# A change to a kernel

A Trainium2 kernel in raw Bass. Each change is traced through the code before it is run; then its result is given, and at the end why.

## The inputs

From the reference program:

~~~python
D_MODEL = 1024
BATCH = 1
SEQ = 256
DEPTH = 1
DEC_BATCH = 8
DEC_SEQ = 1
PAST_LEN = 1024
PAGE_SIZE = 128
HEAD_DIM = 64
NSA_HEADS = 8
NSA_GROUPS = 2
NSA_HPG = NSA_HEADS // NSA_GROUPS
CMP_BLK = 32
CMP_STRIDE = 16
SEL_BLK = 64
N_SEL = 16
WINDOW = 512
MOBA_HEADS = 8
MOBA_BLK = 256
MOBA_TOPK = 3
N_BUCKETS = 32
MAX_DISTANCE = 1024
PEER_HEADS = 8
PEER_N_KEYS = 128
PEER_HALF = 128
PEER_TOPK = 16
N_EXPERTS = PEER_N_KEYS * PEER_N_KEYS
NSA_QB = 64
MOBA_QB = 16
PEER_BLK = 256
DN_ALPHA = (2 * DEPTH) ** 0.25
DN_BETA = (8 * DEPTH) ** -0.25
LN_EPS = 1e-5
NEG = -1e30
SPLIT_SIZES = (NSA_HEADS * HEAD_DIM, 4 * NSA_GROUPS * HEAD_DIM, 2 * NSA_GROUPS * HEAD_DIM,
               3 * NSA_HEADS, MOBA_HEADS * HEAD_DIM, 2 * MOBA_HEADS * HEAD_DIM, 2 * D_MODEL)
N_IN = sum(SPLIT_SIZES)
kernel_name = 'hybrid_nsa_moba_peer_step'
_drawn_inputs = setup_inputs
def setup_inputs(seed: int = 0) -> dict:
    key = jax.random.key(seed)
    ks = jax.random.split(key, 24)
    f32 = jnp.float32
    n_pages = PAST_LEN // PAGE_SIZE
    n_pool = (DEC_BATCH * n_pages * 5) // 4
    win_len = min(WINDOW, PAST_LEN)
    def nrm(k, shape, scale):
        return jax.random.normal(k, shape, f32) * scale
    page_table = jax.random.permutation(ks[5], n_pool)[:DEC_BATCH * n_pages].reshape(DEC_BATCH, n_pages).astype(jnp.int32)
    return {
        'x_prompt': nrm(ks[0], (BATCH, SEQ, D_MODEL), 1.0),
        'x_sample': nrm(ks[1], (DEC_BATCH, DEC_SEQ, D_MODEL), 1.0),
        'cache_nsa': nrm(ks[2], (DEPTH, n_pool, PAGE_SIZE, 4, NSA_GROUPS, HEAD_DIM), 1.0),
        'cache_moba': nrm(ks[3], (DEPTH, n_pool, PAGE_SIZE, 2, MOBA_HEADS, HEAD_DIM), 1.0),
        'state_nsa_win': nrm(ks[4], (DEPTH, DEC_BATCH, win_len, 2, NSA_GROUPS, HEAD_DIM), 1.0),
        'page_table': page_table,
        'w_in': nrm(ks[6], (DEPTH, D_MODEL, N_IN), D_MODEL ** -0.5),
        'nsa_cmp_pe': nrm(ks[7], (DEPTH, 2, CMP_BLK, HEAD_DIM), 0.02),
        'nsa_cmp_w': nrm(ks[8], (DEPTH, 2, CMP_BLK, HEAD_DIM, HEAD_DIM), (CMP_BLK * HEAD_DIM) ** -0.5),
        'w_branch_a': nrm(ks[9], (DEPTH, NSA_HEADS * HEAD_DIM, D_MODEL), (NSA_HEADS * HEAD_DIM) ** -0.5),
        'w_branch_b': nrm(ks[10], (DEPTH, MOBA_HEADS * HEAD_DIM, D_MODEL), (MOBA_HEADS * HEAD_DIM) ** -0.5),
        'w_out': nrm(ks[11], (DEPTH, D_MODEL, D_MODEL), DN_BETA * D_MODEL ** -0.5),
        'ln1_g': 1.0 + nrm(ks[12], (DEPTH, D_MODEL), 0.02),
        'ln1_b': nrm(ks[13], (DEPTH, D_MODEL), 0.02),
        'peer_wq': nrm(ks[14], (DEPTH, D_MODEL, PEER_HEADS * 2 * PEER_HALF), D_MODEL ** -0.5),
        'peer_keys': nrm(ks[15], (DEPTH, PEER_HEADS, 2, PEER_N_KEYS, PEER_HALF), PEER_HALF ** -0.5),
        'peer_u': nrm(ks[16], (DEPTH, N_EXPERTS, D_MODEL), D_MODEL ** -0.5),
        'peer_v': nrm(ks[17], (DEPTH, N_EXPERTS, D_MODEL), DN_BETA),
        'ln2_g': 1.0 + nrm(ks[18], (DEPTH, D_MODEL), 0.02),
        'ln2_b': nrm(ks[19], (DEPTH, D_MODEL), 0.02),
        'rel_bias': nrm(ks[20], (N_BUCKETS, NSA_HEADS + MOBA_HEADS), 0.5),
    }
def setup_inputs(seed=0):
    import zlib
    import numpy as np
    out = dict(_drawn_inputs(seed))
    spreads = {}
    factors = {'nsa_cmp_pe': 3.829, 'ln2_g': 2.91, 'ln2_b': 2.842}
    for name, (base, spread) in spreads.items():
        noise = np.random.default_rng([zlib.crc32(name.encode()), seed]).standard_normal(out[name].shape)
        drawn = base * np.exp(spread * noise) if base else spread * noise
        out[name] = jnp.asarray(drawn.astype(out[name].dtype))
    for name, factor in factors.items():
        out[name] = (out[name] * factor).astype(out[name].dtype)
    return out
~~~

## The kernel

This version passes the check below. Parts that the changes do not touch are left out, as marked.

~~~python
import math
from contextlib import ExitStack
import concourse.bass as bass
from concourse import mybir
F32 = mybir.dt.float32
U32 = mybir.dt.uint32
I32 = mybir.dt.int32
ALU = mybir.AluOpType
ACT = mybir.ActivationFunctionType
AXX = mybir.AxisListType.X
P = 128
D = 1024
KD = D // P
TP = 256
NB = 8
T = TP + NB
HD = 64
# ... lines 18 to 27 left out
ROWS = NB * 8
TOPK = 16
NH = 8
# ... lines 31 to 35 left out
W_MRG = W_CONV + 2
W_BRANCH = W_MRG + 16
W_OUT = W_BRANCH + 8
W_Q = W_OUT + 8
NW = W_Q + 16
RING = 8
# ... lines 42 to 53 stand in the diff
C_HM = C_MASKC + 2
C_GSUM = C_HM + 8
C_SELB = C_GSUM + ROWS
C_IDX = C_SELB + 8
C_DIAG = C_IDX + 16
# ... lines 59 to 63 left out
C_KRED = C_B24 + 3
NCONST = C_KRED + 8
def ring_slots():
    slots, before, loads, last, count = [], [], [], {}, {}
    for n in range(NW):
        slot = n % RING if n < W_MRG else (n - W_MRG) % PGRING if n < W_BRANCH else (n - W_BRANCH + PGRING) % RING
        if n >= W_BRANCH and n - W_BRANCH < RING and slot >= PGRING:
            last[slot] = None
        slots.append(slot)
        before.append(last.get(slot))
        last[slot] = n
        count[slot] = count.get(slot, 0) + 1
        loads.append(count[slot])
# ... lines 77 to 83 stand in the diff
    def __call__(self, ins):
        self.off += 1
        ins.then_inc(self.sem, 1)
        self.eng.wait_ge(self.sem, self.base + self.off)
    def loose(self, ins):
        self.off += 1
        ins.then_inc(self.sem, 1)
    def settle(self):
        self.eng.wait_ge(self.sem, self.base + self.off)
    def enter(self, i, per, first=0):
        self.start, self.per = self.base + self.off, per
        self.base, self.off = i * per + (self.start - first * per), 0
    def leave(self, turns):
        assert self.off == self.per, (self.off, self.per)
        self.base, self.off = 0, self.start + turns * self.per
def hybrid_layer(nc, a):
    ctx = ExitStack()
    with ctx:
        def sb(name, shape, dt=F32):
            return ctx.enter_context(nc.sbuf_tensor(name, shape, dt))
        def sem(name):
            return ctx.enter_context(nc.semaphore(name))
        cst = sb("cst", [P, NCONST])
        x_n = sb("x_n", [P, 3, D])
# ... lines 108 to 111 left out
        big = sb("big", [P, 16384])
        pg_r = sb("pg_r", [P, NPG * PGW])
        ps = ctx.enter_context(nc.psum_tensor("ps", [P, 8, 512], F32))
# ... lines 115 to 177 left out
        scores = feat_r[:, 0:6144]
        keysT = feat_r[:, 6144:8192].rearrange("p (n k) -> p n k", n=16)
        h_rep = feat_r[:, 8192:9216]
        kv_flat = kv_n[:, :, :, :].rearrange("p t n c -> p (t n c)")
        diag = kv_flat[:, 0:2048].rearrange("p (g s k) -> p g s k", g=GROUPS, s=UNROLL)
        qT2 = kv_flat[:, 2048:2048 + 2 * T].rearrange("p (r t) -> p r t", r=2)
        rest = kv_flat[:, 2576:2832].rearrange("p (c k) -> p c k", c=2)
        cand = kv_flat[:, 2832:3088]
        oneh = kv_flat[:, 3088:3344]
        val = kv_flat[:, 3344:3376].rearrange("p (c k) -> p c k", c=2)
        idu = kv_flat[:, 3376:3408].bitcast(U32).rearrange("p (c k) -> p c k", c=2)
        idf = kv_flat[:, 3408:3440].rearrange("p (c k) -> p c k", c=2)
        fpos = kv_flat[:, 3440:3456].bitcast(U32)
        fi = kv_flat[:, 3456:3472].bitcast(U32)
        fif = kv_flat[:, 3472:3488]
        ea = kv_flat[:, 3488:3504]
        eb = kv_flat[:, 3504:3520]
        best = kv_flat[:, 3520:3552].rearrange("p (c k) -> p c k", c=2)
        bexp = kv_flat[:, 3552:3584].rearrange("p (c k) -> p c k", c=2)
        gsum = sb("gsum", [P, 2])
        nbest = sb("nbest", [P, 2])
        alpha_id = qa_r[:, 0:P]
# ... lines 200 to 218 stand in the diff
        w_used = sem("w_used")
        brev_mm, brev_sb, bscr_out, bias_in = (
            sem(n) for n in ("brev_mm", "brev_sb", "bscr_out", "bias_in"))
        proj_sb, gates_sb = sem("proj_sb"), sem("gates_sb")
        kvt_mm, kvt_v, kvt_a = sem("kvt_mm"), sem("kvt_v"), sem("kvt_a")
        ct_in, kcx_sb, comp_sb, vct_mm, vct_sb = (
            sem(n) for n in ("ct_in", "kcx_sb", "comp_sb", "vct_mm", "vct_sb"))
        qza_sb, qzb_sb, qk_mm, s_sb_, mx_sb, exp_sb, tp_mm, pt_v, pt_a, pv_mm, o_sb = (
            sem(n) for n in ("qza_sb", "qzb_sb", "qk_mm", "s_sb", "mx_sb", "exp_sb", "tp_mm", "pt_v", "pt_a", "pv_mm", "o_sb"))
        qz_zero = sem("qz_zero")
        oT_mm, oT_v = sem("oT_mm"), sem("oT_v")
        winpg_in = sem("winpg_in")
        kv_in = [sem("kv_in0"), sem("kv_in1")]
        kv_used = [sem("kv_used0"), sem("kv_used1")]
        vp_in, vp_used, vd_used = ([sem(f"{nm}{q}") for q in range(4)] for nm in ("vp_in", "vp_used", "vd_used"))
        biasd_mm, biasd_sb, qbd_sb, ez_sb, sd_mm = (
            sem(n) for n in ("biasd_mm", "biasd_sb", "qbd_sb", "ez_sb", "sd_mm"))
        dmax_sb, dexp_sb, imp_rd, imp_mm, pd_sb, pdt_mm, pdt_sb, pnew_mm, pnz_sb = (
            sem(n) for n in ("dmax_sb", "dexp_sb", "imp_rd", "imp_mm", "pd_sb", "pdt_mm", "pdt_sb", "pnew_mm", "pnz_sb"))
        od_mm, od_sb, oc_mm, oTd_sb = (sem(n) for n in ("od_mm", "od_sb", "oc_mm", "oTd_sb"))
        m_sb, mix_sb, ln_in, h_sb, hT_mm, hT_sb = (
            sem(n) for n in ("m_sb", "mix_sb", "ln_in", "h_sb", "hT_mm", "hT_sb"))
        keys_in, q_sb, sc_mm, sc_sb = (sem(n) for n in ("keys_in", "q_sb", "sc_mm", "sc_sb"))
# ... lines 242 to 250 stand in the diff
        mgate_sb, mixt_mm, mixt_sb, kev_sb = (sem(n) for n in ("mgate_sb", "mixt_mm", "mixt_sb", "kev_sb"))
        MRG_BANK = [(3, 4)[i % 2] if i < 8 else i % 2 for i in range(16)]
        EXP_AFTER = (1, 2, 2, 2)
        out_w, out_kv, out_y = sem("out_w"), sem("out_kv"), sem("out_y")
        dve_own, pool_own, act_own = sem("dve_own"), sem("pool_own"), sem("act_own")
# ... lines 256 to 260 left out
        def load_values(eng, places, go):
            for half in range(2):
                eng.wait_ge(kv_used[half], NB)
            with eng.Fori(0, NB) as b:
                for q in places:
                    page = [eng.value_load(ptab[0:1, bass.ds(b * NPG + (2 * q + g), 1)], min_val=0, max_val=79) for g in range(2)]
                    eng.wait_ge(vd_used[q], b + 1)
                    eng.sem_inc(go, 1)
                    eng.wait_ge(vp_used[q], b + 1)
                    eng.sem_inc(go, 1)
                    for g in range(2):
                        eng.dma_start(pages[:, 2 * q + g:2 * q + g + 1, :],
                                      a["pack_kv"][1, bass.ds(page[g], 1), :, :].rearrange("a p c -> p a c")).then_inc(vp_in[q], 16)
        @block.sync
        def _(sp):
# ... lines 276 to 280 left out
            sp.dma_start(cst[:, :], a["consts"]).then_inc(cst_in, 16)
# ... lines 282 to 298 left out
            def load_chunk(which, b, first_page, buf, uses):
                if uses is not None:
                    sp.wait_ge(kv_used[buf], uses)
                for g in range(4):
                    page = sp.value_load(ptab[0:1, bass.ds(b * NPG + (first_page + g), 1)], min_val=0, max_val=79)
                    sp.dma_start(pages[:, buf * 4 + g:buf * 4 + g + 1, :],
                                 a["pack_kv"][which, bass.ds(page, 1), :, :].rearrange("a p c -> p a c")).then_inc(kv_in[buf], 16)
# ... lines 306 to 325 left out
            sp.dma_start(x_n[:, 0:2, :], a["x_prompt"].rearrange("(t p) d -> p t d", p=P)).then_inc(x_in, 16)
            sp.dma_start(x_n[0:NB, 2, :], a["x_sample"]).then_inc(x_in, 16)
            for i, nm in enumerate(("ln1_g", "ln1_b", "ln2_g", "ln2_b")):
                sp.wait_ge(w_used, W_BRANCH)
                sp.dma_start(ln_rows[:, i, :], a[nm].broadcast_to([P, D])).then_inc(ln_in, 16)
# ... lines 331 to 334 left out
            sp.dma_start(keysT, a["keysT"]).then_inc(keys_in, 16)
            for n in range(W_Q, NW):
                weight(n)
            sp.wait_ge(h_sb, 3)
# ... lines 339 to 355 stand in the diff
            sp.dma_start(a["y_sample"], x_n[0:NB, 2, :]).then_inc(out_y, 16)
            sp.wait_ge(out_y, 48)
            sp.wait_ge(out_w, 16)
            sp.wait_ge(out_kv, 16 * 9)
        @block.gpsimd
        def _(pool):
# ... lines 362 to 364 left out
            with pool.Fori(0, NB * NPG) as g:
                page = pool.value_load(ptab[0:1, bass.ds(g, 1)], min_val=0, max_val=79)
                pool.dma_start(big[:, :].rearrange("p (g k) -> p g k", k=2 * PAGE)[:, bass.ds(g, 1), :],
                               a["pack_cmp"][bass.ds(page, 1), :, :].rearrange("a p k -> p a k")).then_inc(ct_in, 16)
            pool.wait_ge(brev_sb, 1)
            pool.dma_start(bias_scr, brev[:, :].unsqueeze(1).broadcast_to([16, P, 384])).then_inc(bscr_out, 16)
# ... lines 371 to 380 left out
            def stage_q(j, first):
                for m, tile in ((0, T_QA), (1, T_QB)):
# ... lines 383 to 385 left out
                    for r in range(2):
                        pool.tensor_copy(qz[r * HD:(r + 1) * HD, m:m + 1, r, :],
                                         feat[r * HD:(r + 1) * HD, bass.ds(j + tile, 1), 0:TP]).then_inc(done, 1)
# ... lines 389 to 396 left out
            for r in range(2):
                rows = slice(r * HD, (r + 1) * HD)
                for j in range(NPAIR):
                    st = j * 66 + r
                    own(pool.tensor_scalar(qm[rows, st:st + 264 * 7 + 1:264], feat[rows, T_QB + j, TP:T], SCALE, None, ALU.mult))
                    st = j + 4 * r
                    own(pool.tensor_scalar(qa_r[rows, st:st + 72 * 7 + 1:72], feat[rows, T_QA + j, TP:T], SCALE, None, ALU.mult))
            own.settle()
            pool.engine_nop().then_inc(qbd_sb, 1)
# ... lines 406 to 449 stand in the diff
            nc.scalar.copy(brev[:, :], ps[0:16, 0, 0:384]).then_inc(brev_sb, 1)
            act.sem_inc(proj_sb, 2)
            with act.Fori(0, T_MRG // 2) as i:
                for j in range(2):
                    act.wait_ge(w_used, i * 2 + (j + 1))
                    nc.scalar.copy(feat[:, bass.ds(i * 2 + j, 1), :], ps[:, j:j + 1, 0:T]).then_inc(proj_sb, 1)
# ... lines 456 to 465 left out
            for g in range(1, 12, 2):
                act.wait_ge(kvt_mm, g + 1)
                n = 4 if g % 4 < 3 else 2
                src = ps[:, 2 + g % 2, 0:n * P].rearrange("p (n c) -> p n c", c=P)
                dst = (kv_n[:, g // 4, (g % 4) * 4:(g % 4) * 4 + n, :] if g < 8
                       else smp_n[:, (g % 4) * 4:(g % 4) * 4 + n, :])
                nc.scalar.copy(dst, src if g < 8 else src[0:NB]).then_inc(kvt_a, 1)
# ... lines 473 to 482 left out
            for c in range(2):
                act.wait_ge(w_used, W_CONV + c + 1)
                for g in range(2):
                    src, dst = slice((1 - g) * HD, (2 - g) * HD), slice(g * HD, (g + 1) * HD)
                    lo = 1 - g
                    nc.scalar.copy(other_p[dst, c, :], ps[src, 1 + c, 18 * g + lo:18 * g + lo + 17]).then_inc(csh_sb, 1)
                    nc.scalar.copy(other[dst, c, :, :], ps[src, 4 + 2 * c + g, :].rearrange("p (b n) -> p b n", b=NB)[:, :, lo:lo + NCMP_D]
                                   ).then_inc(csh_sb, 1)
            def exps(u, s):
                act.wait_ge(mx_sb, u + 1)
                w = NCMP_P if s == 0 else None
                for t in range(2):
                    for r in range(2):
# ... lines 496 to 501 left out
                        nc.scalar.activation(v, v, ACT.Exp, bias=small[:, 8 * (s % 2) + i:8 * (s % 2) + i + 1],
                                             accum_out=small[:, 8 * (s % 2) + 4 + i:8 * (s % 2) + 5 + i]).then_inc(exp_sb, 1)
            def turn(u, s):
# ... lines 505 to 525 left out
            for i, v in enumerate((pc, pm, psl, pw)):
# ... lines 527 to 530 left out
                nc.scalar.activation(v, v, ACT.Exp, bias=small[0:ROWS, 32 + i:33 + i],
                                     accum_out=small[0:ROWS, 36 + i:37 + i]).then_inc(dexp_sb, 1)
# ... lines 533 to 553 left out
            for tt in (0, 2):
                act.wait_ge(hT_mm, tt + 1)
                r = P if tt < 2 else NB
                for k in range(KD):
                    nc.scalar.activation(xT[:, k, tt * P:tt * P + r], ps[:, (2, 4, 6)[tt] + k // 4, (k % 4) * P:(k % 4) * P + r], ACT.Identity,
                                         bias=lnT[:, 1, k:k + 1], scale=lnT[:, 0, k:k + 1]).then_inc(hT_sb, 1)
# ... lines 560 to 563 left out
                nc.scalar.copy(qT2[:, n % 2, :], ps[:, n % 2, 0:T]).then_inc(q_sb, 1)
            def keep_scores(n):
                act.wait_ge(sc_mm, n + 1)
                nc.scalar.copy(scores.rearrange("p (t n k) -> p t n k", t=3, n=16)[:, 0:2, n, :],
# ... lines 568 to 579 stand in the diff
                act.wait_ge(gel_sb, g + 1)
                for s in range(UNROLL):
                    own.loose(nc.scalar.activation(wts[:, q, s:s + 1], weight_of(s), ACT.Copy, scale=gel[:, q, s:s + 1]))
                own.settle()
                for s in range(UNROLL):
                    out, src = (diag[:, q, s, 0:NB], cst[:, C_KRED:C_KRED + NB]) if sample else (diag[:, q, s, :], ident)
# ... lines 586 to 598 stand in the diff
                    own.enter(h, GROUPS * UNROLL, lo)
                    for q in range(GROUPS):
                        head_group(tt, h, q)
                own.leave(hi - lo)
# ... lines 603 to 606 left out
            for n in range(2, AHEAD):
                query(n)
                if n > 2:
# ... lines 610 to 617 stand in the diff
            heads(0, 3, 7)
            for q in range(GROUPS):
                head_group(0, 7, q)
            for q in range(GROUPS):
                head_group(1, 0, q)
            deviation(0)
            heads(1, 1, 7)
# ... lines 625 to 632 stand in the diff
        def _(pe):
            mm, tp = nc.tensor.matmul, nc.tensor.transpose
            pe.wait_ge(tab_in, 32)
# ... lines 636 to 693 left out
            def scores(u, j, s):
# ... lines 695 to 744 left out
            def decode_scores(c):
                half, b = divmod(c, NB)
# ... lines 747 to 895 left out
            def key_scores(n):
                pe.wait_ge(q_sb, n + 1)
                if n >= 2:
                    pe.wait_ge(sc_sb, 2 * (n - 1))
# ... lines 900 to 911 left out
            def residual(tt):
                for c in range(2):
                    if tt < 2:
                        mm(ps[:, 4 + 2 * tt + c, :], alpha_id, x_n[:, tt, c * 512:(c + 1) * 512], start=True, stop=False)
                    else:
# ... lines 917 to 931 stand in the diff
            key_scores(0)
            key_scores(1)
            for n in range(2, AHEAD):
                query(n)
                if n > 2:
                    key_scores(n - 1)
# ... lines 938 to 945 stand in the diff
                    key_scores(AHEAD + g - 1)
            pe.wait_ge(q_sb, 16)
            residual(2)
            for tt, first in ((0, 3), (1, 0)):
                with pe.Fori(first, 7) as h:
                    for q in range(GROUPS):
# ... lines 952 to 958 stand in the diff
            own = Chain(dve, dve_own)
            v = nc.vector
            TT, TS, STT = v.tensor_tensor, v.tensor_scalar, v.scalar_tensor_tensor
            for q in range(4):
                dve.sem_inc(vd_used[q], 1)
                dve.sem_inc(vp_used[q], 1)
            own.loose(v.memset(ez[:, :, :], 0.0))
            dve.wait_ge(bscr_out, 16)
            for g in range(0, 12, 2):
                dve.wait_ge(kvt_mm, g + 1)
                n = 4
                src = ps[:, 2 + g % 2, 0:n * P].rearrange("p (n c) -> p n c", c=P)
                dst = (kv_n[:, g // 4, (g % 4) * 4:(g % 4) * 4 + n, :] if g < 8 else smp_n[:, (g % 4) * 4:(g % 4) * 4 + n, :])
                v.tensor_copy(dst, src if g < 8 else src[0:NB]).then_inc(kvt_v, 1)
# ... lines 973 to 992 left out
            for c in range(2):
                dve.wait_ge(csh_sb, 4 * (c + 1))
                half = [slice(g * HD, (g + 1) * HD) for g in range(2)]
# ... lines 996 to 998 left out
                for g in range(2):
                    dst = (kc_dk[:, :], vc_dT)[c].rearrange("p (b n) -> p b n", b=NB)
                    STT(dst[half[g]], ps[half[g], 4 + 2 * c + g, :].rearrange("p (b n) -> p b n", b=NB)[:, :, g:g + NCMP_D],
                        kc_p[half[g], c, 16:17], other[half[g], c, :, :], ALU.add, ALU.add).then_inc(comp_sb, 1)
# ... lines 1003 to 1011 left out
            def add_bias(u, j, s):
# ... lines 1013 to 1017 left out
                if s == 0:
# ... lines 1019 to 1023 left out
                    v.tensor_reduce(mx, buf[:, 0:60].rearrange("p (i n) -> p i n", i=4), AXX, ALU.max, negate=True).then_inc(mx_sb, 1)
                    v.engine_nop().then_inc(s_sb_, 1)
                else:
# ... lines 1027 to 1034 left out
                    v.tensor_reduce(mx[:, 0:2], buf[:, 512:768].rearrange("p (i n) -> p i n", i=2), AXX, ALU.max, negate=True).then_inc(mx_sb, 1)
                    v.engine_nop().then_inc(s_sb_, 1)
            def weigh(u, j, s):
# ... lines 1038 to 1057 left out
                src = ps[:, 4, 0:256].rearrange("p (t r d) -> p t r d", t=2, r=2)
# ... lines 1059 to 1157 left out
            TT(pnz[:, :, :], sm[0:NB, 96:120].unsqueeze(1).broadcast_to([NB, NB, 24]),
               cst[0:NB, C_DIAG:C_DIAG + 8].unsqueeze(2).broadcast_to([NB, NB, 24]), ALU.mult).then_inc(pnz_sb, 1)
            first_head = PE_COLS // HD
            def weigh_pages(b):
                for half in range(2):
                    for q in (2 * half, 2 * half + 1):
                        dve.wait_ge(vp_in[q], 32 * (b + 1))
                        TT(vprod[:, 2 * (q % 2):2 * (q % 2) + 2, :].rearrange("p g (h d) -> p g h d", d=HD),
                           pages[:, 2 * q:2 * q + 2, PE_COLS:512].rearrange("p g (h d) -> p g h d", d=HD),
                           pTm[:, 2 * q:2 * q + 2, b * 8 + first_head:b * 8 + 8].unsqueeze(3).broadcast_to([P, 2, 8 - first_head, HD]),
                           ALU.mult).then_inc(vd_used[q], 1)
# ... lines 1169 to 1177 left out
            def own_columns(b):
# ... lines 1179 to 1182 left out
                TT(sel_m[:, b % 2, :], ps[0:NB, 4 + 2 * (b % 2), :], cst[0:NB, C_MM:C_MM + 512], ALU.mult).then_inc(od_sb, 1)
# ... lines 1184 to 1190 left out
            for n in range(8):
# ... lines 1192 to 1196 left out
                TT(mT[:, n, :], mT[:, n, :], mtmp[:, 0:T], ALU.add).then_inc(m_sb, 1)
# ... lines 1198 to 1204 left out
            for n in range(8):
# ... lines 1206 to 1208 left out
                STT(x_n[0:NB, 2, cols], x_n[0:NB, 2, cols], ALPHA, ps[0:NB, 2 + n % 2, 2 * P:3 * P], ALU.mult, ALU.add).then_inc(mix_sb, 1)
# ... lines 1210 to 1217 left out
            TS(dev1[:, 1, :], mean_var[:, :, 1], EPS, None, ALU.add).then_inc(var_sb, 1)
            dve.wait_ge(std_sb, 1)
            own(v.reciprocal(dev1[:, 1, :], dev1[:, 0, :]))
            for tt in range(3):
                r = P if tt < 2 else NB
                TS(x_n[0:r, tt, :], x_n[0:r, tt, :], mean_var[0:r, tt, 0:1], dev1[0:r, 1, tt:tt + 1], ALU.subtract, ALU.mult).then_inc(nrm_sb, 1)
            dve.wait_ge(ln_in, 80)
            dve.wait_ge(hT_mm, 2)
            for k in range(KD):
                TS(xT[:, k, P:TP], ps[:, 4 + k // 4, (k % 4) * P:(k % 4 + 1) * P], lnT[:, 0, k:k + 1], lnT[:, 1, k:k + 1], ALU.mult, ALU.add).then_inc(hT_sb, 1)
# ... lines 1228 to 1243 left out
            def layer_norm(tt, g, done, src=None):
                r = P if tt < 2 else NB
                xr = x_n[0:r, tt, :]
                src = xr if src is None else src
                own.loose(v.bn_stats(stats[0:r, 0:6], src[:, 0:512]))
                own.loose(v.bn_stats(stats[0:r, 6:12], src[:, 512:1024]))
                own.settle()
                own(v.bn_aggr(stats[0:r, 12:14], stats[0:r, 0:12].rearrange("p (a b) -> p a b", a=2)))
                TS(stats[0:r, 14:15], stats[0:r, 13:14], EPS, None, ALU.add).then_inc(var_sb, 1)
                dve.wait_ge(std_sb, norms[0] + 1)
                norms[0] += 1
                own(v.reciprocal(stats[0:r, 14:15], stats[0:r, 15:16]))
# ... lines 1256 to 1267 stand in the diff
                    own.settle()
                    carry()
# ... lines 1270 to 1312 stand in the diff
                dve.sem_inc(nm_sb, 1)
            def dot(g, q, turn, hrow):
# ... lines 1315 to 1363 stand in the diff
    "y_prompt": (TP, D), "y_sample": (NB, D), "nsa_prompt": (TP, 512), "moba_prompt": (TP, 1024),
    "win_prompt": (TP, 256), "nsa_sample": (NB, 512), "moba_sample": (NB, 1024), "win_sample": (NB, 512, 256),
}
OUT_NAMES = list(OUT_SHAPES)
# ... lines 1368 to 1372 left out
def shape_constants(np):
    def one_hot(dist):
        flat = np.asarray(dist).reshape(-1)
        oh = np.zeros((33, flat.size), np.float32)
        rows = np.where(flat < 0, 32, bucket(np, np.maximum(flat, 0)))
        oh[rows, np.arange(flat.size)] = 1.0
# ... lines 1379 to 1402 left out
def kernel(**inputs):
# ... lines 1404 to 1437 left out
    tab_ext = np.concatenate([rb_p, np.full((1, 16), NEG, np.float32)], axis=0)
    tab_dec = np.stack([np.tile(rb[:, 0:8], (1, NB)), np.tile(rb[:, 8:16], (1, NB))], axis=1)
    onehot, consts = shape_constants(np)
    keysT = i["peer_keys"][0].reshape(16, P, P).transpose(2, 0, 1)
    arrays = {
        "tab_ext": tab_ext, "tab_dec": tab_dec, "onehot": onehot, "consts": consts,
        "xT": x_all.T.reshape(KD, P, T).transpose(1, 0, 2).reshape(P, KD * T),
        "x_prompt": i["x_prompt"][0], "x_sample": i["x_sample"][:, 0], "wall": wall,
        "win_state": win.reshape(NB, 512, 256), "page_table": i["page_table"].reshape(1, NB * NPG),
        "pack_cmp": pack_cmp, "pack_kv": np.stack([pack_k, pack_v]), "win_kT": win_kT, "win_vr": win_vr,
# ... lines 1448 to 1454 stand in the diff
    for name, v in arrays.items():
        v = np.ascontiguousarray(v)
        feeds[name] = v
        aps[name] = nc.dram_tensor(name, v.shape, mybir.dt.from_np(v.dtype), kind="ExternalInput").ap()
    for name, shape in OUT_SHAPES.items():
        aps[name] = nc.dram_tensor(name, shape, F32, kind="ExternalOutput").ap()
    hybrid_layer(nc, aps)
    r = run(nc, [feeds], core_ids=[0]).results[0]
    return (
        r["y_prompt"].reshape(1, TP, D), r["y_sample"].reshape(NB, 1, D),
# ... lines 1465 to 1468 left out
~~~

## The check

Each version is built for the chip and then run in the instruction-level simulator with its race detector on. The run must end, and the outputs must be finite and agree with the reference within bounds. A version can fail by a data race, a semaphore race, a deadlock, NaN or inf, wrong values, a read of memory that it has not written, or a refusal by the build. The simulator fills memory that was never written with NaN and refuses most reads of bytes that still belong to an earlier tile.

## Change 1, to the kernel above

~~~diff
--- before.py
+++ after.py
@@ -42,12 +42,14 @@
 PGRING = 3
 PGW = 640
 PE_COLS = 1 * P
-UNROLL = 4
-GROUPS = 4
+UNROLL = 2
+GROUPS = 8
 HEAD_T = 2
+SLOTS = 8
+TURN_G = SLOTS // UNROLL
 TURN0 = (0, P // 8, P // 4)
 TURNS = P // 4 + 1
-AHEAD = 16 + 2 - 3 * GROUPS
+AHEAD = 16 + 2 - 3 * 4
 C_ID = 0
 C_ONE = C_ID + P
 C_MASKC = C_ONE + P
@@ -77,7 +79,11 @@
     return slots, before, loads
 W_SLOT, W_BEFORE, W_LOADS = ring_slots()
 def found(tt, h):
-    return h + 1 if tt == 0 else h * 2 + (NH + 1)
+    if tt == 0:
+        return h + 1
+    return NH + 1 if isinstance(h, int) and h == 0 else h + (NH + 2)
+FOUND_S = NH + 2
+ROWS_S = NB * NH
 class Chain:
     def __init__(self, eng, sem):
         self.eng, self.sem, self.base, self.off = eng, sem, 0, 0
@@ -200,19 +206,18 @@
         ln_rows = pg_r[:, 0:4096].rearrange("p (n d) -> p n d", n=4)
         gk = sb("gk", [P, 3, P])
         eidx = sb("eidx", [P, 3, P], U32)
-        idx_u = sb("idx_u", [P, 2, UNROLL], U32)
-        idx_v = sb("idx_v", [P, 2, UNROLL], U32)
+        idx_r = sb("idx_r", [P, 2, SLOTS], U32)
         dots = sb("dots", [P, GROUPS, UNROLL])
         gel = sb("gel", [P, GROUPS, UNROLL])
         wts = sb("wts", [P, GROUPS, UNROLL])
         gk_s = sb("gk_s", [P, 8])
         eidx_s = sb("eidx_s", [P, 8], U32)
-        u_rows = big[:, 0:8192].rearrange("p (s d) -> p s d", s=8)
-        v_rows = big[:, 8192:16384].rearrange("p (s d) -> p s d", s=8)
+        uv_rows = big[:, :].rearrange("p (s c) -> p s c", s=SLOTS)
         bias_scr = nc.dram_tensor("bias_scr", (16, P, 384), F32).ap()
         h_scr = nc.dram_tensor("h_scr", (NB, D), F32).ap()
         g_scr = nc.dram_tensor("g_scr", (NB, P), F32).ap()
         e_scr = nc.dram_tensor("e_scr", (NB, P), U32).ap()
+        s_scr = nc.dram_tensor("s_scr", (NB, NH * 256), F32).ap()
         cst_in, tab_in, oh_in, pt_in, xT_in, x_in = (sem(n) for n in ("cst_in", "tab_in", "oh_in", "pt_in", "xT_in", "x_in"))
         pe_in = sem("pe_in")
         w_in = [sem(f"w_in{i}") for i in range(RING)]
@@ -242,9 +247,9 @@
         fsub_sb, gexp_sb, e_sb, hs_out, gs_out, es_out, hrep_in, gks_in, eis_in = (
             sem(n) for n in ("fsub_sb", "gexp_sb", "e_sb", "hs_out", "gs_out", "es_out", "hrep_in", "gks_in", "eis_in"))
         idx_st, idx_go = sem("idx_st"), sem("idx_go")
-        u_in = [sem(f"u_in{i}") for i in range(8)]
-        v_in = [sem(f"v_in{i}") for i in range(8)]
-        u_used, v_used, gel_sb = sem("u_used"), sem("v_used"), sem("gel_sb")
+        uv_in = [sem(f"uv_in{i}") for i in range(SLOTS)]
+        dot_sb, v_used, gel_sb = sem("dot_sb"), sem("v_used"), sem("gel_sb")
+        ss_out, ss_in = sem("ss_out"), sem("ss_in")
         diag_sb, nm_sb, y_sb, dve_go = sem("diag_sb"), sem("nm_sb"), sem("y_sb"), sem("dve_go")
         nrm_sb, csh_sb, sp_go, pool_go = sem("nrm_sb"), sem("csh_sb"), sem("sp_go"), sem("pool_go")
         var_sb, std_sb = sem("var_sb"), sem("std_sb")
@@ -339,17 +344,21 @@
             sp.dma_start(h_scr, x_n[0:NB, 2, :]).then_inc(hs_out, 16)
             sp.wait_ge(hs_out, 16)
             sp.dma_start(h_rep, h_scr.unsqueeze(1).broadcast_to([NB, TOPK, D])).then_inc(hrep_in, 16)
-            sp.wait_ge(y_sb, 1)
-            sp.dma_start(a["y_prompt"][0:P, :], x_n[:, 0, :]).then_inc(out_y, 16)
-            sp.wait_ge(nm_sb, 3 * NH)
-            sp.dma_start(g_scr, gk[0:NB, 2, :]).then_inc(gs_out, 16)
-            sp.dma_start(e_scr, eidx[0:NB, 2, :]).then_inc(es_out, 16)
+            sp.wait_ge(sc_sb, 32)
+            sp.dma_start(s_scr, scores[0:NB, 4096:6144]).then_inc(ss_out, 16)
+            sp.wait_ge(ss_out, 16)
+            sp.dma_start(scores[0:ROWS_S, 4096:4352], s_scr.rearrange("b (h k) -> (b h) k", h=NH)).then_inc(ss_in, 16)
+            sp.wait_ge(nm_sb, FOUND_S)
+            sp.dma_start(g_scr.rearrange("b (h k) -> (b h) k", h=NH), gk[0:ROWS_S, 2, 0:TOPK]).then_inc(gs_out, 16)
+            sp.dma_start(e_scr.rearrange("b (h k) -> (b h) k", h=NH), eidx[0:ROWS_S, 2, 0:TOPK]).then_inc(es_out, 16)
             sp.wait_ge(gs_out, 16)
             sp.wait_ge(es_out, 16)
             with nc.allow_non_contiguous_dma(reason="a small re-layout"):
                 for h in range(NH):
                     sp.dma_start(gk_s[:, h:h + 1], g_scr.rearrange("n (h k) -> n k h", h=NH)[:, :, h:h + 1]).then_inc(gks_in, 16)
                     sp.dma_start(eidx_s[:, h:h + 1], e_scr.rearrange("n (h k) -> n k h", h=NH)[:, :, h:h + 1]).then_inc(eis_in, 16)
+            sp.wait_ge(y_sb, 1)
+            sp.dma_start(a["y_prompt"][0:P, :], x_n[:, 0, :]).then_inc(out_y, 16)
             sp.wait_ge(y_sb, 2)
             sp.dma_start(a["y_prompt"][P:TP, :], x_n[:, 1, :]).then_inc(out_y, 16)
             sp.wait_ge(y_sb, 3)
@@ -406,44 +415,30 @@
             with pool.Fori(1, NPAIR) as j:
                 stage_q(j, False)
             load_values(pool, (1, 3), pool_go)
-            def fetch(kind, half, turn, idx_ap, count):
-                if not (isinstance(turn, int) and turn == 0):
-                    pool.wait_ge((u_used, v_used)[kind], turn * 8 + (4 * half - 4))
-                    pool.sem_inc(idx_go, 1)
-                staged = (idx_u, idx_v)[kind]
-                pool.tensor_copy(staged[:, half, :], idx_ap).then_inc(idx_st, 1)
-                pool.wait_ge(idx_st, count)
+            def fetch_turn(turn, half, idx_ap):
+                zero = isinstance(turn, int) and turn == 0
+                pool.tensor_copy(idx_r[:, half, :], idx_ap).then_inc(idx_st, 1)
+                pool.wait_ge(idx_st, turn + 1)
                 pool.sem_inc(idx_go, 1)
-                table, slots, landed = ((a["peer_u"], u_rows, u_in), (a["peer_v"], v_rows, v_in))[kind]
-                for s in range(UNROLL):
-                    slot = half * UNROLL + s
-                    off = bass.IndirectOffsetOnAxis(ap=staged[:, half, s:s + 1], axis=0)
-                    pool.indirect_dma_start(slots[:, slot, :], None, table, off).then_inc(landed[slot], 16)
-            def fetch_turn(turn, at, src, before):
-                zero = isinstance(turn, int) and turn == 0
-                c = 1 if zero else turn * 4
-                fetch(0, 0, turn, src(at), c)
-                if not zero:
-                    fetch(1, 1, turn + (-1), before, c + 1)
-                fetch(0, 1, turn, src(at + UNROLL), 2 if zero else c + 2)
-                fetch(1, 0, turn, src(at), 3 if zero else c + 3)
-            before = None
+                for g in range(TURN_G):
+                    if not zero:
+                        pool.wait_ge(v_used, turn * SLOTS + (UNROLL * (g + 1) - SLOTS))
+                        pool.sem_inc(idx_go, 1)
+                    for s in range(UNROLL):
+                        slot = g * UNROLL + s
+                        off = bass.IndirectOffsetOnAxis(ap=idx_r[:, half, slot:slot + 1], axis=0)
+                        pool.indirect_dma_start(uv_rows[:, slot, :], None, a["peer_uv"], off).then_inc(uv_in[slot], 16)
+            def rows_of_head(tt, h):
+                pool.wait_ge(e_sb, found(tt, h))
+                pool.sem_inc(idx_go, 1)
+                for i in range(HEAD_T):
+                    fetch_turn(h * HEAD_T + (TURN0[tt] + i), i, eidx[:, tt, bass.ds(h * TOPK + i * SLOTS, SLOTS)])
             for tt in range(2):
-                src = lambda at, tt=tt: eidx[:, tt, bass.ds(at, UNROLL)]
-                def rows_of_head(h, peeled):
-                    pool.wait_ge(e_sb, found(tt, h))
-                    pool.sem_inc(idx_go, 1)
-                    for i in range(HEAD_T):
-                        at = h * TOPK + i * 8
-                        fetch_turn(h * HEAD_T + (TURN0[tt] + i), at, src, before if peeled and i == 0 else src(at + (-UNROLL)))
-                rows_of_head(0, True)
+                rows_of_head(tt, 0)
                 with pool.Fori(1, NH) as h:
-                    rows_of_head(h, False)
-                before = src(P - UNROLL)
+                    rows_of_head(tt, h)
             pool.wait_ge(eis_in, 16 * NH)
-            fetch_turn(TURN0[2], 0, lambda at: eidx_s[:, bass.ds(at, UNROLL)], before)
-            before = eidx_s[:, UNROLL:2 * UNROLL]
-            fetch(1, 1, TURNS - 1, before, 4 * TURNS)
+            fetch_turn(TURN0[2], 0, eidx_s[:, :])
         @block.scalar
         def _(act):
             act.wait_ge(brev_mm, 1)
@@ -568,12 +563,12 @@
                                ps[:, 2 + n % 2, 0:2 * P].rearrange("p (t k) -> p t k", t=2)).then_inc(sc_sb, 1)
                 nc.scalar.copy(scores[0:NB, (32 + n) * P:(33 + n) * P], ps[0:NB, 2 + n % 2, 2 * P:3 * P]).then_inc(sc_sb, 1)
             def expert_exps(count, c):
-                r = (P, NB)[c]
+                r = (P, ROWS_S)[c]
                 act.wait_ge(fsub_sb, count)
                 nc.scalar.activation(bexp[0:r, c, :], best[0:r, c, :], ACT.Exp, bias=nbest[0:r, c:c + 1],
                                      accum_out=gsum[0:r, c:c + 1]).then_inc(gexp_sb, 1)
             def weights(g, q, weight_of, sample=False):
-                act.wait_ge(u_used, g * UNROLL + UNROLL)
+                act.wait_ge(dot_sb, g * UNROLL + UNROLL)
                 nc.scalar.activation(gel[:, q, :], dots[:, q, :], ACT.Gelu).then_inc(gel_sb, 1)
                 if not (isinstance(g, int) and g < GROUPS):
                     act.wait_ge(v_used, g * UNROLL + (UNROLL - GROUPS * UNROLL))
@@ -586,13 +581,13 @@
                     nc.scalar.activation(out, src, ACT.Copy, scale=wts[:, q, s:s + 1]).then_inc(diag_sb, 1)
             def head_group(tt, h, q):
                 last = isinstance(h, int) and h == NH - 1
-                if q == (1 if tt == 0 and isinstance(h, int) and h == 0 else 0) and not (last and tt == 1):
-                    expert_exps(NH + 1 if last else found(tt, h + 1), 0)
-                if q == 2 and (last and tt == 0 or tt == 1 and not last):
-                    expert_exps(NH + 2 if last else h * 2 + (NH + 4), 1)
+                if q == 4 and not (last and tt == 1):
+                    expert_exps(NH + 1 if last else h + (NH + 3) if tt else found(0, h + 1), 0)
+                if q == 6 and last and tt == 0:
+                    expert_exps(FOUND_S, 1)
                 if q == 0:
                     act.wait_ge(nm_sb, found(tt, h))
-                weights(h * GROUPS + (2 * TURN0[tt] + q), q,
+                weights(h * GROUPS + (TURN_G * TURN0[tt] + q), q,
                         lambda s: gk[:, tt, bass.ds(h * TOPK + (q * UNROLL + s), 1)])
             def heads(tt, lo, hi):
                 with act.Fori(lo, hi) as h:
@@ -610,8 +605,10 @@
                     keep_scores(n - 1)
             expert_exps(1, 0)
             head_group(0, 0, 0)
+            head_group(0, 0, 1)
             for g in range(17 - AHEAD):
-                head_group(0, *divmod(g + 1, GROUPS))
+                for i in range(2):
+                    head_group(0, *divmod(2 * g + 2 + i, GROUPS))
                 if AHEAD + g < 16:
                     query(AHEAD + g)
                 keep_scores(AHEAD + g - 1)
@@ -625,8 +622,8 @@
             for q in range(GROUPS):
                 head_group(1, 7, q)
             act.wait_ge(gks_in, 16 * NH)
-            for q in range(2):
-                weights(2 * TURN0[2] + q, q, lambda s: gk_s[:, q * UNROLL + s:q * UNROLL + s + 1], sample=True)
+            for q in range(TURN_G):
+                weights(TURN_G * TURN0[2] + q, q, lambda s: gk_s[:, q * UNROLL + s:q * UNROLL + s + 1], sample=True)
             deviation(1)
             deviation(2)
         @block.tensor
@@ -917,15 +914,15 @@
                         mm(ps[0:NB, c, :], alpha_id[0:NB, 0:NB], x_n[0:NB, 2, c * 512:(c + 1) * 512], start=True, stop=False)
             def add_rows(tt, h, q):
                 for s in range(UNROLL):
-                    slot = (q % 2) * UNROLL + s
-                    pe.wait_ge(diag_sb, h * TOPK + (8 * TURN0[tt] + q * UNROLL + s + 1))
-                    pe.wait_ge(v_in[slot], h * (16 * HEAD_T) + (16 * (TURN0[tt] + q // 2) + 16))
-                    stop = isinstance(h, int) and s == UNROLL - 1 and (tt == 2 and q == 1 or h == 7 and q == GROUPS - 1)
+                    slot = (q % TURN_G) * UNROLL + s
+                    pe.wait_ge(diag_sb, h * TOPK + (SLOTS * TURN0[tt] + q * UNROLL + s + 1))
+                    stop = isinstance(h, int) and s == UNROLL - 1 and (tt == 2 and q == TURN_G - 1 or h == 7 and q == GROUPS - 1)
                     for c in range(2):
+                        row = uv_rows[:, slot, D + c * 512:D + (c + 1) * 512]
                         if tt < 2:
-                            last = mm(ps[:, 4 + 2 * tt + c, :], diag[:, q, s, :], v_rows[:, slot, c * 512:(c + 1) * 512], start=False, stop=stop)
+                            last = mm(ps[:, 4 + 2 * tt + c, :], diag[:, q, s, :], row, start=False, stop=stop)
                         else:
-                            last = mm(ps[0:NB, c, :], diag[:, q, s, 0:NB], v_rows[:, slot, c * 512:(c + 1) * 512], start=False, stop=stop)
+                            last = mm(ps[0:NB, c, :], diag[:, q, s, 0:NB], row, start=False, stop=stop)
                     last.then_inc(v_used, 1)
             query(0)
             query(1)
@@ -938,8 +935,9 @@
             pe.wait_ge(h_sb, 4)
             residual(0)
             residual(1)
-            for g in range(3 * GROUPS):
-                add_rows(0, *divmod(g, GROUPS))
+            for g in range(12):
+                for i in range(2):
+                    add_rows(0, *divmod(2 * g + i, GROUPS))
                 if AHEAD + g < 16:
                     query(AHEAD + g)
                 if AHEAD + g <= 16:
@@ -952,7 +950,7 @@
                         add_rows(tt, h, q)
                 for q in range(GROUPS):
                     add_rows(tt, 7, q)
-            for q in range(2):
+            for q in range(TURN_G):
                 add_rows(2, 0, q)
         @block.vector
         def _(dve):
@@ -1256,12 +1254,12 @@
                 own(TS(xr, src, stats[0:r, 12:13], stats[0:r, 14:15], ALU.subtract, ALU.mult))
                 own(TT(xr, xr, ln_rows[0:r, g, :], ALU.mult))
                 TT(xr, xr, ln_rows[0:r, g + 1, :], ALU.add).then_inc(done, 1)
-            def find(tt, h, c):
-                r = P if tt < 2 else NB
+            def find(tt, h, part):
+                r, c = (P, 0) if tt < 2 else (ROWS_S, 1)
                 halves = range(2)
+                gv = best[0:r, c, :]
                 carry = lambda: dve.sem_inc(dve_go, 1)
-                own(v.tensor_copy(rest[0:r, :, :].rearrange("p c k -> p (c k)"), scores[0:r, bass.ds(h * 256 + tt * 2048, 256)]))
-                for k in (0, 8):
+                def largest(k):
                     carry()
                     for i in halves:
                         own.loose(v.max(val[0:r, i, k:k + 8], rest[0:r, i, :]))
@@ -1270,43 +1268,48 @@
                     for i in halves:
                         own.loose(v.max_index(idu[0:r, i, k:k + 8], val[0:r, i, k:k + 8], rest[0:r, i, :]))
                     own.settle()
-                    if k == 0:
-                        carry()
-                        for i in halves:
-                            own.loose(v.match_replace(rest[0:r, i, :], val[0:r, i, 0:8], rest[0:r, i, :], -3.0e38))
-                        own.settle()
-                own.loose(v.tensor_copy(idf[0:r], idu[0:r]))
-                own(TT(cand[0:r].rearrange("p (i j) -> p i j", i=16), val[0:r, 0, :].unsqueeze(2).broadcast_to([r, 16, 16]),
-                       val[0:r, 1:2, :].broadcast_to([r, 16, 16]), ALU.add))
-                gv = best[0:r, c, :]
-                carry()
-                own(v.max(gv[:, 0:8], cand[0:r]))
-                own.loose(TS(nbest[0:r, c:c + 1], gv[:, 0:1], -1.0, None, ALU.mult))
-                carry()
-                own(v.max_index(fpos[0:r, 0:8], gv[:, 0:8], cand[0:r]))
-                carry()
-                own(v.match_replace(cand[0:r], gv[:, 0:8], cand[0:r], -3.0e38))
-                carry()
-                own(v.max(gv[:, 8:16], cand[0:r]))
-                dve.sem_inc(fsub_sb, 1)
-                carry()
-                own(v.max_index(fpos[0:r, 8:16], gv[:, 8:16], cand[0:r]))
-                io = cst[0:r, C_IDX:C_IDX + 16].unsqueeze(1).broadcast_to([r, 16, 16])
-                oh = oneh[0:r].rearrange("p (k i) -> p k i", k=16)
-                for half, dst in ((0, ea), (1, eb)):
-                    if half == 0:
-                        own(TS(fi[0:r], fpos[0:r], 4, None, ALU.logical_shift_right))
-                    else:
-                        own(TS(fi[0:r], fpos[0:r], 15, None, ALU.bitwise_and))
-                    own(v.tensor_copy(fif[0:r], fi[0:r]))
-                    own(TT(oh, fif[0:r].unsqueeze(2).broadcast_to([r, 16, 16]), io, ALU.is_equal))
-                    own(TT(oh, oh, idf[0:r, half:half + 1, :].broadcast_to([r, 16, 16]), ALU.mult))
-                    own(v.tensor_reduce(dst[0:r], oh, AXX, ALU.add))
-                own(STT(ea[0:r], ea[0:r], 128.0, eb[0:r], ALU.mult, ALU.add))
-                own(v.tensor_copy(eidx[0:r, tt, bass.ds(h * TOPK, TOPK)], ea[0:r]))
-                dve.sem_inc(e_sb, 1)
-            def normalise(tt, h, c, count):
-                r = P if tt < 2 else NB
+                if part == 0:
+                    own(v.tensor_copy(rest[0:r, :, :].rearrange("p c k -> p (c k)"), scores[0:r, bass.ds(h * 256 + tt * 2048, 256)]))
+                    largest(0)
+                    carry()
+                    for i in halves:
+                        own.loose(v.match_replace(rest[0:r, i, :], val[0:r, i, 0:8], rest[0:r, i, :], -3.0e38))
+                    own.settle()
+                elif part == 1:
+                    largest(8)
+                    own.loose(v.tensor_copy(idf[0:r], idu[0:r]))
+                    own(TT(cand[0:r].rearrange("p (i j) -> p i j", i=16), val[0:r, 0, :].unsqueeze(2).broadcast_to([r, 16, 16]),
+                           val[0:r, 1:2, :].broadcast_to([r, 16, 16]), ALU.add))
+                elif part == 2:
+                    carry()
+                    own(v.max(gv[:, 0:8], cand[0:r]))
+                    own.loose(TS(nbest[0:r, c:c + 1], gv[:, 0:1], -1.0, None, ALU.mult))
+                    carry()
+                    own(v.max_index(fpos[0:r, 0:8], gv[:, 0:8], cand[0:r]))
+                    carry()
+                    own(v.match_replace(cand[0:r], gv[:, 0:8], cand[0:r], -3.0e38))
+                    carry()
+                    own(v.max(gv[:, 8:16], cand[0:r]))
+                    dve.sem_inc(fsub_sb, 1)
+                    carry()
+                    own(v.max_index(fpos[0:r, 8:16], gv[:, 8:16], cand[0:r]))
+                else:
+                    io = cst[0:r, C_IDX:C_IDX + 16].unsqueeze(1).broadcast_to([r, 16, 16])
+                    oh = oneh[0:r].rearrange("p (k i) -> p k i", k=16)
+                    for half, dst in ((0, ea), (1, eb)):
+                        if half == 0:
+                            own(TS(fi[0:r], fpos[0:r], 4, None, ALU.logical_shift_right))
+                        else:
+                            own(TS(fi[0:r], fpos[0:r], 15, None, ALU.bitwise_and))
+                        own(v.tensor_copy(fif[0:r], fi[0:r]))
+                        own(TT(oh, fif[0:r].unsqueeze(2).broadcast_to([r, 16, 16]), io, ALU.is_equal))
+                        own(TT(oh, oh, idf[0:r, half:half + 1, :].broadcast_to([r, 16, 16]), ALU.mult))
+                        own(v.tensor_reduce(dst[0:r], oh, AXX, ALU.add))
+                    own(STT(ea[0:r], ea[0:r], 128.0, eb[0:r], ALU.mult, ALU.add))
+                    own(v.tensor_copy(eidx[0:r, tt, bass.ds(h * TOPK, TOPK)], ea[0:r]))
+                    dve.sem_inc(e_sb, 1)
+            def normalise(tt, h, count):
+                r, c = (P, 0) if tt < 2 else (ROWS_S, 1)
                 dve.wait_ge(gexp_sb, count)
                 own(v.reciprocal(gsum[0:r, c:c + 1], gsum[0:r, c:c + 1]))
                 own(TS(gk[0:r, tt, bass.ds(h * TOPK, TOPK)], bexp[0:r, c, :], gsum[0:r, c:c + 1], None, ALU.mult))
@@ -1315,49 +1318,56 @@
                 if not (isinstance(g, int) and g < GROUPS):
                     dve.wait_ge(gel_sb, g + (1 - GROUPS))
                 for s in range(UNROLL):
-                    slot = (q % 2) * UNROLL + s
-                    dve.wait_ge(u_in[slot], turn * 16 + 16)
-                    v.tensor_tensor_reduce(out=u_rows[:, slot, :], in0=u_rows[:, slot, :], in1=hrow, scale=1.0, scalar=0.0,
-                                           op0=ALU.mult, op1=ALU.add, accum_out=dots[:, q, s:s + 1]).then_inc(u_used, 1)
-            def head(tt, h, coming, late=0):
+                    slot = (q % TURN_G) * UNROLL + s
+                    dve.wait_ge(uv_in[slot], turn * 16 + 16)
+                    v.tensor_tensor_reduce(out=uv_rows[:, slot, 0:D], in0=uv_rows[:, slot, 0:D], in1=hrow, scale=1.0, scalar=0.0,
+                                           op0=ALU.mult, op1=ALU.add, accum_out=dots[:, q, s:s + 1]).then_inc(dot_sb, 1)
+            def head(tt, h, before, after, scored=None):
                 for q in range(GROUPS):
-                    if q % 2 == late and q // 2 < len(coming):
-                        find(*coming[q // 2][0:3])
-                    dot(h * GROUPS + (2 * TURN0[tt] + q), q, h * HEAD_T + (TURN0[tt] + q // 2), x_n[:, tt, :])
-                for job in coming:
-                    normalise(*job)
-            def coming(tt, h):
-                one = [(tt, h + 1, 0, found(tt, h + 1))]
-                return one + [(2, h + 1, 1, h * 2 + (NH + 4))] if tt else one
+                    if q == 6 and scored is not None:
+                        dve.wait_ge(sc_sb, scored)
+                    for job in before.get(q, ()):
+                        find(*job)
+                    dot(h * GROUPS + (TURN_G * TURN0[tt] + q), q, h * HEAD_T + (TURN0[tt] + q // TURN_G), x_n[:, tt, :])
+                    for job in after.get(q, ()):
+                        normalise(*job)
+            def steady(tt, h):
+                head(tt, h, {0: [(tt, h + 1, 2)], 1: [(tt, h + 1, 3)], 6: [(tt, h + 2, 0)], 7: [(tt, h + 2, 1)]},
+                     {6: [(tt, h + 1, h + (NH + 3) if tt else h + 2)]}, None if tt else h * 4 + 12)
             def heads(tt, lo, hi, per):
                 with dve.Fori(lo, hi) as h:
                     own.enter(h, per, lo)
-                    if tt == 0:
-                        dve.wait_ge(sc_sb, h * 4 + 8)
-                    head(tt, h, coming(tt, h))
+                    steady(tt, h)
                 own.leave(hi - lo)
             dve.wait_ge(sc_sb, 4)
-            find(0, 0, 0)
-            normalise(0, 0, 0, 1)
+            for part in range(4):
+                find(0, 0, part)
+            normalise(0, 0, 1)
             dve.wait_ge(sc_sb, 8)
+            find(0, 1, 0)
+            find(0, 1, 1)
             at = own.base + own.off
-            head(0, 0, coming(0, 0), late=1)
+            steady(0, 0)
             per = own.base + own.off - at
-            heads(0, 1, 7, per)
-            head(0, 7, [(1, 0, 0, NH + 1), (2, 0, 1, NH + 2)])
+            heads(0, 1, 6, per)
+            head(0, 6, {0: [(0, 7, 2)], 1: [(0, 7, 3)], 6: [(1, 0, 0)], 7: [(1, 0, 1)]}, {6: [(0, 7, NH)]})
+            dve.wait_ge(ss_in, 16)
+            head(0, 7, {0: [(1, 0, 2)], 1: [(1, 0, 3)], 2: [(2, 0, 0)], 3: [(2, 0, 1)], 4: [(2, 0, 2)], 5: [(2, 0, 3)],
+                        6: [(1, 1, 0)], 7: [(1, 1, 1)]}, {6: [(1, 0, NH + 1)], 7: [(2, 0, FOUND_S)]})
             at = own.base + own.off
-            head(1, 0, coming(1, 0))
+            steady(1, 0)
             per = own.base + own.off - at
             def tile_out(tt):
                 dve.wait_ge(v_used, 8 * (TURN0[tt] + P // 8 if tt < 2 else TURNS))
                 src = ps[0:NB, 0:2, :] if tt == 2 else ps[:, 4 + 2 * tt:6 + 2 * tt, :]
                 layer_norm(tt, 2, y_sb, src.rearrange("p a b -> p (a b)"))
             tile_out(0)
-            heads(1, 1, 7, per)
-            head(1, 7, [])
+            heads(1, 1, 6, per)
+            head(1, 6, {0: [(1, 7, 2)], 1: [(1, 7, 3)]}, {6: [(1, 7, 2 * NH + 1)]})
+            head(1, 7, {}, {})
             dve.wait_ge(hrep_in, 16)
-            for q in range(2):
-                dot(2 * TURN0[2] + q, q, TURN0[2], h_rep)
+            for q in range(TURN_G):
+                dot(TURN_G * TURN0[2] + q, q, TURN0[2], h_rep)
             tile_out(1)
             tile_out(2)
 OUT_SHAPES = {
@@ -1448,7 +1458,7 @@
         "peT": np.concatenate([pe, pe], axis=2), "keysT": keysT,
         "ln1_g": i["ln1_g"], "ln1_b": i["ln1_b"], "ln2_g": i["ln2_g"], "ln2_b": i["ln2_b"],
         "ln1_T": np.stack([i["ln1_g"].reshape(KD, P).T, i["ln1_b"].reshape(KD, P).T], axis=1),
-        "peer_u": i["peer_u"][0], "peer_v": i["peer_v"][0],
+        "peer_uv": np.concatenate([i["peer_u"][0], i["peer_v"][0]], axis=1),
     }
     nc = bacc.Bacc("TRN2", target_bir_lowering=False, num_devices=1)
     feeds, aps = {}, {}
~~~

### Trace

1. Diff in order.
 - Constants: UNROLL 4→2, GROUPS 4→8, new SLOTS=8, TURN_G=4. AHEAD = 18-12 = 6.
 - `found`, FOUND_S=10: counts for `e_sb`, `nm_sb`, `fsub_sb`, `gexp_sb`; ROWS_S=64: rows of the sample.
 - Buffers: `idx_r` replaces `idx_u`/`idx_v`; `uv_rows` covers all of `big`; new DRAM `s_scr`.
 - Semaphores: `uv_in[8]`, `dot_sb`, `ss_out`, `ss_in`; `u_used`, `u_in`, `v_in` go.
 - SP: sample scores go through `s_scr` to 64 partitions; gk/eidx relayout moves ahead of `y_prompt`.
 - Pool: one gather per slot from `peer_uv`.
 - ACT: new exp positions, 2 groups per step.
 - PE: `add_rows` drops its landing wait and reads the D..2D half.
 - DVE: `find` in four parts, new schedule.
 - Host: `peer_uv` is a concatenation on axis 1.

2. Shapes. `big` is 16384 columns: 8 slots × 2048. A `peer_uv` row is 2048 floats, u first and v second. The dot reads `0:D`, PE reads `D + c*512`, c=0,1: 1024..2047. `diag` is 8·2·128 = 2048 columns, as before 4·4·128. `idx_r` holds 16 words per partition and replaces two tensors of 8 words, so SBUF does not grow. The semaphore count falls: 18 out, 11 in.

3. Do the find counts match their order? DVE runs part 3 for (0,0)..(0,7) = 1..8, then in head(0,7) (1,0) = 9 at q=1 and (2,0) = 10 at q=5, then (1,1) = 11 at q=1 of head (1,0), up to (1,7) = 17. `found(1,0)`=9, `found(1,h)`=h+10 gives 11..17, FOUND_S=10. Normalise order is the same: (1,0) after q=6, (2,0) after q=7. ACT exp counts: tile 0, h → h+2; last head → 9 at q=4, 10 at q=6; tile 1, h → h+11, so h=0 gives 11 and h=6 gives 17. The DVE waits are h+2, 8, 9, 10, h+11, 17. All agree.

4. Are shared find scratch tiles overwritten while live? Parts 0,1 of head h+2 at q=6,7 rewrite `rest`, `val`, `idu`, `idf`, `cand`; parts 2,3 of head h+1 ended at q=1. The normalise after q=6 uses only `bexp`, `gsum`. `best` and `nbest` are rewritten at q=0 of the next head, after `dve.wait_ge(gexp_sb, count)` proved the exp complete. `bexp` is rewritten by ACT only after the next `fsub_sb`, which DVE issues after normalise. In head(0,7): (1,0) parts 2,3 at q=0,1, (2,0) at q=2..5, (1,1) at 6,7, no interleaving; the sample uses c=1 for the values that ACT reads. Each part ends in `own(...)` or a settle, and `own` waits for every earlier loose increment, `idf` and `nbest` included.

5. Score availability. Head k needs `sc_sb` ≥ 4(k+1). The prologue waits 4 for head 0 and 8 for head 1. `steady(0,h)` waits 4h+12 at q=6 for head h+2: 12 at h=0, 24 at h=3, 32 at h=5. head(0,6) and head(0,7) read tile 1, complete at 32. Correct.

6. Can that wait deadlock? ACT step g runs groups 2g+2, 2g+3, then `keep_scores(5+g)`. Value 4h+12 needs n=2h+5, g=2h, thus ACT groups up to 4h+3, while DVE has dotted up to 8h+5. PE needs groups up to 4h+1 before `key_scores(2h+5)`. No cycle. ACT covers groups 0,1 plus 22 over g=0..10, ending at 23; PE 24 over g=0..11. Both then start loops at head 3.

7. Gather slots. For turn t, group g Pool waits `turn * SLOTS + (UNROLL * (g + 1) - SLOTS)`: t=1,g=0 → 2; t=1,g=3 → 8; t=32,g=3 → 256. That is PE's count for the same slots in turn t-1. PE increments `v_used` per slot, in order, 8 per turn. Group G needs only PE group G-4, which needs the ACT and DVE work of G-4: progress holds. Does head h+1's fetch arrive? Its `e_sb` comes at q=1 of head h.

8. PE lost `v_in`. Who orders its read of the v half? DVE waits `uv_in[slot]` ≥ turn*16+16, the full 16 for that one DMA (the Trainium skill's DMA page: only the full increment means the data landed). It increments `dot_sb` at completion, ACT waits `g * UNROLL + UNROLL`, and makes `diag_sb`, for which PE waits. With h=0,q=5,s=1 PE waits 12 and reads slot 3, loaded in turn 1; ACT had waited dot_sb 12. Transitive order closes it. The DVE's in-place product ends before `dot_sb`, hence before `v_used` releases the slot.

9. `idx_r` reuse. Turn t+2 overwrites half t%2. Before that, turn t+1's g=3 waited for v_used 8(t+1), so all gathers of turn t landed. `idx_st` rises once per turn and is awaited at turn+1. Turn 32 uses half 0, last used by turn 30.

10. Does turn 0 now write `big` too early? The old order wrote columns 0..12287 after `e_sb` 1, and 12288..16383 after `u_used` 4, which also implied `sc_sb` 8. Now slots 6,7 are written after `e_sb` 1 alone. Anything there would have to be used only between scores 1 and 3; queries 4,5 and all later ones were unordered with the old write as well, and they use the same kinds of operands. The aliases in the omitted lines cannot be seen, a small residue.

11. `dots`, `wts`, `gel`, `diag`. A dot at group g≥8 waits gel_sb g-7: group g-8 was read. ACT waits v_used 2(g-7), so group g-8's diag was consumed before wts and diag are rewritten. ACT's per-head own count is 8·2 = 16, matching `own.enter(h, GROUPS * UNROLL, lo)`. DVE's `per` is measured on steady(0,0) and steady(1,0), whose own operations do not depend on h.

12. Sample path. SP waits sc_sb 32, writes [8,2048], waits ss_out 16, then loads [64,256] where row b*8+h holds head h. DVE waits ss_in 16 before find(2,0,0), which reads `scores[0:64, 4096:4352]`: the loaded bytes. The overwrite of rows 0..7 follows ss_out, and nothing later reads the old layout. Rows 8..63 there were last feature data; ACT's and PE's later phases precede sc_sb 32. Results in gk/eidx[0:64,2,0:16] go to g_scr/e_scr as (b h) k, so [n, h*16+k] is unchanged for the relayout. SP waits nm_sb 10, after e_sb 10. SP does not depend on head(0,7), so the DVE wait is satisfiable; Pool's `eis_in` then follows.

13. ACT/DVE around head(0,7): exp 10 at ACT q=6 needs fsub 10, raised before DVE's q=4 dot. DVE's normalise after q=7 needs ACT through group 5. No cycle. exp of 64 rows reads `best[0:64,1]`, `nbest[0:64,1]`, written for 64 rows.

14. Tail. Tile 0 waits v_used 128, tile 1 256, tile 2 264. ACT's deviation(0) follows head_group(1,0,*), and DVE's tile_out(0) follows steady(1,0), which raises all those dots. The `stop` flags fall on q=7 of head 7 and on q=3 of the sample. SP's y stores come later but block nothing.

15. Weighing. No certain fault appears. The riskiest new access is PE's unguarded read of `uv_rows[..., D:]`, closed by `dve.wait_ge(uv_in[slot], turn * 16 + 16)` through dot_sb and diag_sb; next is the sample rows' reload, closed by `dve.wait_ge(ss_in, 16)`. A residue remains in unseen aliases of `big` and of the upper score rows. The forecast is a pass.

Verdict before the run: it passes the check (chance of passing: 84 in 100).

### Result

The version passed the check. It also gave the right result on a Trainium2 chip.

## Why change 1 passed

A near version deadlocked:

~~~text
DeadlockException: Deadlock detected!
simulate(): machine quiescent with 49 timeline(s) still parked — deadlock:
  core 0 I-1154: parked on SemWait { wait: SyncWait { sync_type: semaphore, id: 209, ant_name: Some("v_used"), wait_mode: sem_ge_imm, wait_value: Some(2), wait_reg: None }, receive_overhead_ns: 8 }
  core 0 I-1804: parked on SemWait { wait: SyncWait { sync_type: semaphore, id: 208, ant_name: Some("dot_sb"), wait_mode: sem_ge_imm, wait_value: Some(2), wait_reg: None }, receive_overhead_ns: 8 }
[cut]
~~~

From that version to this one:

~~~diff
--- before.py
+++ after.py
@@ -1323,6 +1323,8 @@
                     v.tensor_tensor_reduce(out=uv_rows[:, slot, 0:D], in0=uv_rows[:, slot, 0:D], in1=hrow, scale=1.0, scalar=0.0,
                                            op0=ALU.mult, op1=ALU.add, accum_out=dots[:, q, s:s + 1]).then_inc(dot_sb, 1)
-            def head(tt, h, before, after):
+            def head(tt, h, before, after, scored=None):
                 for q in range(GROUPS):
+                    if q == 6 and scored is not None:
+                        dve.wait_ge(sc_sb, scored)
                     for job in before.get(q, ()):
                         find(*job)
@@ -1331,8 +1333,6 @@
                         normalise(*job)
             def steady(tt, h):
-                if tt == 0:
-                    dve.wait_ge(sc_sb, h * 4 + 12)
                 head(tt, h, {0: [(tt, h + 1, 2)], 1: [(tt, h + 1, 3)], 6: [(tt, h + 2, 0)], 7: [(tt, h + 2, 1)]},
-                     {6: [(tt, h + 1, h + (NH + 3) if tt else h + 2)]})
+                     {6: [(tt, h + 1, h + (NH + 3) if tt else h + 2)]}, None if tt else h * 4 + 12)
             def heads(tt, lo, hi, per):
                 with dve.Fori(lo, hi) as h:
~~~

The easiest place to break is the first trip of `steady(0, 0)`. DVE needs `sc_sb` 12 for head 2, and `keep_scores` adds 2 each, so n=5 must be kept. ACT keeps n up to 4 (`sc_sb` 10) before its groups, and `keep_scores(AHEAD + g - 1)` at g=0 comes only after groups 0..3. Group 0 needs `act.wait_ge(dot_sb, g * UNROLL + UNROLL)`, that is 2.

The near version waited for 12 at the top of `steady`, before any dot. ACT waited for dots and DVE for scores. The message shows `dot_sb` parked at 2, likely ACT's group 0, and `v_used` parked at 2, likely Pool's turn 1, group 0 (8 + 2 - 8). It does not print DVE's own wait.

Here `if q == 6 and scored is not None` puts the wait after groups 0..5. In general ACT needs groups through 4h+3, and DVE has issued through 8h+5 by then. At the top it had issued only through 8h-1: short at h=0 and just enough at h=1 (7 against 7), so only the first trip closed the cycle.

The rule comes from the code and the message: a wait must not precede, on its engine, work that its increment depends on. The passing run and the chip run confirm the order.

The trace in hindsight. Step 6 decided it: 4h+3 against 8h+5 is right, and step 5 found the q=6 wait.

Step 2, "18 out": 17 go, `u_in` 8, `v_in` 8 and `u_used`; 11 in is right.

Step 4, "which DVE issues after normalise": not for (2,0). Its `fsub_sb` comes at q=4 of head(0,7), before (1,0)'s normalise after q=6. It is safe because it uses c=1.

Step 12, "SP does not depend on head(0,7)": true only up to `ss_in`; `nm_sb` 10 is raised after that head's q=7.

Step 10, "queries 4,5 ... were unordered with the old write as well": false for query 4. PE issues `query(4)` before `key_scores(3)`, which `sc_sb` 8 needs, so the old write to columns 12288..16383 came after query 4. Only queries 5 and 6 were unordered with it, and the change also drops the order against queries 2, 3 and 4.

The rest of step 10 and step 12's "last feature data" rested on left-out lines. The passes leave no visible fault from those doubts, for the order that ran.

To carry over. When a semaphore wait is added or moved in a rescheduled software pipeline, count for the first trip which of the waiting engine's own later increments the awaited value needs, through every other engine, and check that they are issued before the wait.
